# A change to a kernel

A Trainium2 kernel in raw Bass. Each change is traced through the code before it is run; then its result is given, and at the end why.

## The inputs

From the reference program:

~~~python
D_MODEL = 1024
BATCH = 1
SEQ = 1024
DEPTH = 1
CHUNK = 64
Q_BLOCK = 128
SB_HEAD_DIM = 64
SB_WIDTH = D_MODEL // 2
SB_HEADS = SB_WIDTH // SB_HEAD_DIM
GLA_HEADS = 4
GLA_K_WIDTH = D_MODEL // 4
GLA_V_WIDTH = D_MODEL // 2
GLA_KEY_DIM = GLA_K_WIDTH // GLA_HEADS
GLA_VAL_DIM = GLA_V_WIDTH // GLA_HEADS
GLA_RANK = 16
GLA_GATE_TEMP = 16.0
N_BRANCH = 2
EPS = 1e-6
IN_SPLITS = (SB_WIDTH, SB_WIDTH, SB_WIDTH, SB_WIDTH,
             GLA_K_WIDTH, GLA_K_WIDTH, GLA_V_WIDTH, GLA_V_WIDTH,
             GLA_RANK,
             D_MODEL, D_MODEL)
N_IN = 4 * SB_WIDTH + 2 * GLA_K_WIDTH + 2 * GLA_V_WIDTH + GLA_RANK + N_BRANCH * D_MODEL
kernel_name = "stickbreak_gla_gated_hybrid"
_drawn_inputs = setup_inputs
def setup_inputs(seed: int = 0) -> dict:
    key = jax.random.key(seed)
    ks = jax.random.split(key, 12)
    f32 = jnp.float32
    x = jax.random.normal(ks[0], (BATCH, SEQ, D_MODEL), f32)
    g_pre = 1.0 + 0.02 * jax.random.normal(ks[1], (DEPTH, D_MODEL), f32)
    w_in = jax.random.normal(ks[2], (DEPTH, D_MODEL, N_IN), f32) * D_MODEL ** -0.5
    b_gate = 0.01 * jax.random.normal(ks[3], (DEPTH, N_BRANCH * D_MODEL), f32)
    w_alpha_up = jax.random.normal(ks[4], (DEPTH, GLA_RANK, GLA_K_WIDTH), f32) * GLA_RANK ** -0.5
    b_alpha_up = 0.01 * jax.random.normal(ks[5], (DEPTH, GLA_K_WIDTH), f32)
    g_gla_norm = 1.0 + 0.02 * jax.random.normal(ks[6], (DEPTH, GLA_VAL_DIM), f32)
    w_o_sb = jax.random.normal(ks[7], (DEPTH, SB_WIDTH, D_MODEL), f32) * SB_WIDTH ** -0.5
    w_o_gla = jax.random.normal(ks[8], (DEPTH, GLA_V_WIDTH, D_MODEL), f32) * GLA_V_WIDTH ** -0.5
    w_out = jax.random.normal(ks[9], (DEPTH, D_MODEL, D_MODEL), f32) * D_MODEL ** -0.5
    g_final = 1.0 + 0.02 * jax.random.normal(ks[10], (D_MODEL,), f32)
    return {"x": x, "g_pre": g_pre, "w_in": w_in, "b_gate": b_gate,
            "w_alpha_up": w_alpha_up, "b_alpha_up": b_alpha_up, "g_gla_norm": g_gla_norm,
            "w_o_sb": w_o_sb, "w_o_gla": w_o_gla, "w_out": w_out, "g_final": g_final}
def setup_inputs(seed=0):
    import zlib
    import numpy as np
    out = dict(_drawn_inputs(seed))
    spreads = {}
    factors = {'g_pre': 3.721,
     'b_gate': 28.864,
     'b_alpha_up': 24.25,
     'g_gla_norm': 23.582,
     'g_final': 8.487}
    for name, (base, spread) in spreads.items():
        noise = np.random.default_rng([zlib.crc32(name.encode()), seed]).standard_normal(out[name].shape)
        drawn = base * np.exp(spread * noise) if base else spread * noise
        out[name] = __import__('jax').numpy.asarray(drawn.astype(out[name].dtype))
    for name, factor in factors.items():
        out[name] = (out[name] * factor).astype(out[name].dtype)
    return out
~~~

## The kernel

This version passes the check below. Parts that the changes do not touch are left out, as marked.

~~~python
from contextlib import ExitStack
import concourse.bass as bass
from concourse import mybir
ALU = mybir.AluOpType
ACT = mybir.ActivationFunctionType
F32 = mybir.dt.float32
F32R = mybir.dt.float32r
BF16 = mybir.dt.bfloat16
I32 = mybir.dt.int32
P = 128
HALF = 512
NEG = -1.0e30
EPS = 1e-6
D = 1024
SEQ = 1024
SBW = D // 2
HD = 64
GKW = D // 4
GVW = D // 2
DV = 128
CH = 64
RANK = 16
KT = D // P
ST = SEQ // P
# ... lines 25 to 38 left out
STACK_STEPS = (9, 14)
SECOND_STEPS = (1, 3)
# ... lines 41 to 43 left out
    steps, at = [], 0
# ... lines 45 to 50 left out
    for step in range(STEPS):
        if step in (1, 2):
# ... lines 53 to 92 left out
NP = 7
PROD_BANK = (0, 1, 2, 3, 0, 2, 3)
# ... lines 95 to 100 stand in the diff
    numbers, at = {}, 0
    for ev in gla_events():
# ... lines 103 to 105 left out
        elif ev[0] == "sc":
# ... lines 107 to 109 left out
TURN = turn_numbers()
ROUNDS = plan_rounds()
RPP = len(ROUNDS)
R0 = 2 * KT
LAST_ROUND = {r[2]: n for n, r in enumerate(ROUNDS) if r[0] == "w"}
def stickbreak_gla_hybrid(nc, x, g_pre, w_in, b_gate, w_alpha_up, b_alpha_up, g_gla_norm,
                          w_o_sb, w_o_gla, w_out, g_final, out):
    x_rows = x[0].rearrange("(t p) d -> t p d", p=P)
    out_rows = out[0].rearrange("(t p) d -> t p d", p=P)
# ... lines 119 to 121 left out
    w_out_v = w_out[0].rearrange("(k p) c -> p k c", p=P)
    with ExitStack() as ctx:
        base = (nc.sbuf_base + 63) // 64 * 64
        K = 1024
        def at(name, kb, shape, dt=F32):
            return nc.alloc_sbuf_tensor_at(name, shape, dt, offset=base + int(kb * K))
# ... lines 128 to 136 left out
        stats = at("stats", 25.75, [P, 64])
        w_up = at("w_up", 27, [P, GKW])
# ... lines 139 to 141 left out
        F = 124
# ... lines 143 to 186 left out
        mT = at("mT", F + 40, [P, KT, SEQ])
# ... lines 188 to 193 left out
        gw_hi = [at(f"gw_hi{j}", kb, [P, 4, P], F32R) for j, kb in enumerate(ITEM_AT)]
        gw_lo = [at(f"gw_lo{j}", kb + 2, [P, 4, P], F32R) for j, kb in enumerate(ITEM_AT)]
# ... lines 196 to 202 left out
        wout_raw = [at(f"wout_raw{c}", kb, [P, 2, HALF]) for c, kb in enumerate(WOUT_AT)]
        wout_hi = [at("wout_hi0", 92, [P, KT, HALF], F32R), at("wout_hi1", 108, [P, KT, HALF], F32R)]
# ... lines 205 to 217 stand in the diff
        tr = [bank("tr0"), bank("tr1")]
        sc = bank("sc", 2)
# ... lines 220 to 226 left out
        ring4 = [sc[:, 0:HALF], sc[:, HALF:2 * HALF], ob[0][:, :], ob[1][:, :]]
        gate_banks = [[pj[0][:, :], pj[1][:, :], tr[0][:, :], tr[1][:, :]], ring4]
        def sem(name):
            return ctx.enter_context(nc.semaphore(name))
# ... lines 231 to 240 left out
        x_normed = sem("x_normed")
# ... lines 242 to 246 left out
        proj_ready = sem("proj_ready")
# ... lines 248 to 256 left out
        tr_ready = sem("tr_ready")
# ... lines 258 to 263 left out
        up_loaded = sem("up_loaded")
# ... lines 265 to 284 left out
        m_ready = sem("m_ready")
# ... lines 286 to 293 left out
        prod_done = sem("prod_done")
        p1_copied = sem("p1_copied")
        comb = sem("comb")
        sig_a = sem("sig_a")
        sig_b = sem("sig_b")
        m_step = sem("m_step")
# ... lines 300 to 302 left out
        wout_loaded = [sem(f"wout_loaded{c}") for c in range(KT)]
        mt_hi = sem("mt_hi")
# ... lines 305 to 310 stand in the diff
        o5_ready = sem("o5_ready")
        o5_free = sem("o5_free")
        ss5 = sem("ss5")
        rstd5 = sem("rstd5")
        y_done = sem("y_done")
        tail_step = sem("tail_step")
        tail_out = sem("tail_out")
        stored = [sem("stored0"), sem("stored1")]
        block = ctx.enter_context(nc.Block())
        N4 = 28
        R3 = R0 + RPP * PAIRS
# ... lines 322 to 333 left out
        def _(sp):
            def load_x(tiles):
                for t in tiles:
                    sp.dma_start(x_t[:, t, :], x_rows[t]).then_inc(x_loaded[t], 16)
            def load(n, col, slot):
                if not isinstance(n, int):
                    col = sp.snap(col)
                if not isinstance(n, int) or n >= 2:
                    sp.wait_ge(lo_done, n - 1)
                sp.dma_start(w_raw[:, slot, :, :], w_in_v[:, :, bass.ds(col, P)])\
                    .then_inc(raw_loaded[slot], 16)
            load_x(range(4))
            load(0, COL_Q, 0)
            load(1, COL_K, 1)
# ... lines 348 to 355 stand in the diff
                for part in (k_hi, k_lo):
                    sp.dma_start(part[e][other, :].bitcast(F32), part[e][own, :].bitcast(F32)).then_inc(twin_done[e], 16)
            def feed(i, col_q, col_k):
                load(4 * i + 6, COL_V + P + P * i, 0)
                twin(1, 4 * i + 4)
                load(4 * i + 7, COL_Z + P + P * i, 1)
# ... lines 362 to 371 stand in the diff
            for n, col in GLA_COL.items():
                load(n, col, n % 2)
# ... lines 374 to 377 left out
            def load_y(n):
                sp.wait_ge(lo_done, n - 1)
                parts = ((0, 0), (0, 1)) if n == 30 else Y_PARTS[n]
                for side, loaded in enumerate((raw_loaded, half_loaded)):
                    u, br = parts[side]
# ... lines 383 to 400 left out
            for n in range(31, Y_LAST + 1):
                if n + 2 <= Y_LAST:
                    load_y(n + 2)
                if n == 36:
                    sp.wait_ge(t_lo, 12)
                    load_graw(0)
                store_y(n)
            sp.wait_ge(item_lo, NP)
            load_graw(1)
            for parity in range(2):
                sp.wait_ge(y_stored[parity], 16 * (Y_BANKS - 4) // 2)
# ... lines 412 to 418 stand in the diff
                sp.wait_ge(item_lo, NP * (v + 1))
                if v + 1 < NP:
# ... lines 421 to 424 left out
                sp.wait_ge(m_step, 3 * v)
                load_back(v)
# ... lines 427 to 453 stand in the diff
            pool.memset(ident_bf[:, :], 0.0).then_inc(const_done, 1)
            pool.memset(mask_neg[:, :], 0.0).then_inc(const_done, 1)
            pool.wait_ge(const_done, 3)
            pool.affine_select(out=ident_bf[:, :], in_=ident_bf[:, :], compare_op=ALU.not_equal, fill=1.0, base=0,
# ... lines 458 to 463 stand in the diff
            pool.memset(sT[:, :, :, :], 0.0).then_inc(const_done, 1)
            pool.wait_ge(const_done, 8)
            pool.affine_select(out=mask8[:, :, :], in_=mask8[:, :, :], compare_op=ALU.is_ge, fill=0.0, base=CH,
                               pattern=[[0, ST], [1, CH]], channel_multiplier=-1).then_inc(const_done, 1)
            pool.wait_ge(const_done, 9)
            pool.affine_select(out=mask8[0:CH, :, :], in_=mask8[0:CH, :, :], compare_op=ALU.is_ge, fill=0.0, base=0,
                               pattern=[[0, ST], [1, CH]], channel_multiplier=-1).then_inc(const_done, 1)
# ... lines 471 to 476 stand in the diff
            pe.wait_ge(vec_loaded, 64)
            pe.transpose(pj[0][:, 0:27], vec_rows[:, :], ident[0:27, 0:27]).then_inc(vec_turned, 1)
            def turn_first(t):
                pe.wait_ge(x_normed, t + 1)
                for k in range(KT - 1):
                    mm = pe.transpose(first7[k][:, P * t:P * t + P], x_t[:, t, P * k:P * k + P], ident[:, :])
                    if t == 3:
                        mm.then_inc(tr_ready, 1)
            def turn_x(rounds):
                for r in rounds:
                    g, k = r // KT, r % KT
                    pe.wait_ge(tr_free, turn_after(r))
                    for t in range(4):
                        if k == 0:
                            pe.wait_ge(x_normed, 4 * g + t + 1)
                        mm = pe.transpose(x_bank(r)[:, P * t:P * t + P],
# ... lines 493 to 749 left out
            def gate_block(v, j):
                bank_of = gate_banks[v % 2][PROD_BANK[j]]
# ... lines 752 to 761 left out
                if v >= 2 and j in (1, 2, 3):
                    pe.wait_ge(comb, 5 * (v - 2) + (1, 4, 5)[j - 1])
                if j == 4:
                    pe.wait_ge(p1_copied, v + 1)
                if j in (5, 6):
                    pe.wait_ge(comb, 5 * v + j - 3)
                pe.wait_ge(item_lo, NP * v + j + 1)
                for k in range(4):
                    for p in range(3):
                        mm = pe.matmul(bank_of, (gw_lo if p == 2 else gw_hi)[j][:, k, :], moving[j][p == 1][:, k, :],
                                       start=(j < 4 and k == 0 and p == 0), stop=(k == 3 and p == 2),
                                       skip_group_check=True)
                mm.then_inc(prod_done, 1)
# ... lines 775 to 801 stand in the diff
            act.sem_inc(gate_free, 2)
            load_small(act)
            act.wait_ge(const_done, 1)
            act.wait_ge(cols_ready, 1)
            act.activation(scratch[:, :], stats[:, 63:64], ACT.Sqrt)
            def row_norms(tiles):
                for t in tiles:
# ... lines 809 to 811 left out
                    act.activation(junk[:, :], x_t[:, t, :], ACT.Square, accum_out=stats[:, t:t + 1])\
                        .then_inc(sq_done, 1)
                    act.wait_ge(sq_done, 2 * t + 1)
                    act.activation(stats[:, 8 + t:9 + t], stats[:, t:t + 1], ACT.Sqrt,
                                   bias=stats[:, 63:64], scale=1.0 / D).then_inc(sq_done, 1)
            def h_high(rounds):
                for r in rounds:
                    g, k = r // KT, r % KT
                    act.wait_ge(tr_ready, r + 1)
                    act.activation(h_hi[:, k, HALF * g:HALF * g + HALF], x_bank(r)[:, :], ACT.Copy,
                                   scale=cols[:, k:k + 1]).then_inc(tr_act, 1)
# ... lines 823 to 836 left out
            def stage_whole(dst, c, h):
                act.wait_ge(proj_ready, c + 1)
                act.wait_ge(proj_free, c)
                lo, mid, hi = HALF * h, HALF * h + 256, HALF * h + HALF
# ... lines 841 to 849 left out
            h_high(range(4))
            high_part(1, 1, 1, None, None)
            h_high(range(4, KT))
            row_norms(range(4, 6))
            act.wait_ge(lr_loaded, 16)
            act.activation(w_lr[:, :, 0:RANK], lr_raw[:, :, :], ACT.Copy).then_inc(lr_split, 1)
            row_norms([6])
            act.wait_ge(raw2_loaded, 16)
            act.activation(w2_hi[:, :, :], w2_raw[:, :, :], ACT.Copy).then_inc(hi_done, 1)
            row_norms([7])
# ... lines 860 to 876 stand in the diff
                act.activation(scratch[:, :], stats[:, 63:64], ACT.Sigmoid)
                for step in range(STEPS):
                    if step < 16:
                        keys = (step % 8 + 1) * P
                        act.wait_ge(scores_ready, 16 * i + step + 1)
                        act.activation(surv[:, step % 2, 0:keys], sc[:, 0:keys], ACT.Sigmoid, scale=-HD ** -0.5)
                        act.activation(beta[:, step % 2, 0:keys], sc[:, 0:keys], ACT.Sigmoid, scale=HD ** -0.5)\
                            .then_inc(sig_done, 1)
                    for n, r in enumerate(ROUNDS):
                        if r[0] == "v" and r[1] == step:
                            act.wait_ge(tr_ready, RPP * i + R0 + n + 1)
# ... lines 888 to 892 left out
                    if step in STACK_STEPS and not last:
                        part = STACK_STEPS.index(step)
# ... lines 895 to 1080 left out
            for v in range(NP):
# ... lines 1082 to 1099 left out
                act.activation(gates2[:, 1, HALF:SEQ], gates2[:, 1, HALF:SEQ], ACT.Sigmoid,
                               bias=cols[:, 17 + v:18 + v]).then_inc(sig_b, 1)
                if v + 1 < NP:
                    high_item(v + 1, 3)
                act.wait_ge(prod_done, NP * v + 5)
                act.activation(gates2[:, 0, 0:HALF], gate_banks[v % 2][0], ACT.Sigmoid,
                               bias=cols[:, 9 + v:10 + v]).then_inc(sig_a, 1)
# ... lines 1107 to 1111 left out
                act.wait_ge(comb, 5 * v + 4)
                act.activation(gates2[:, 0, HALF:SEQ], gates2[:, 0, HALF:SEQ], ACT.Sigmoid,
# ... lines 1114 to 1151 stand in the diff
            dve.sem_inc(o_free, 2)
            dve.memset(stats[:, 63:64], EPS).then_inc(cols_ready, 1)
# ... lines 1154 to 1156 left out
            dve.tensor_tensor_scan(ramp[:, 1, :], ramp[:, 0, :], ramp[:, 0, :], 0.0, ALU.mult, ALU.add)\
# ... lines 1158 to 1177 left out
            def h_low(rounds):
                for r in rounds:
                    g, k = r // KT, r % KT
                    hs = slice(HALF * g, HALF * g + HALF)
                    dve.wait_ge(tr_act, r + 1)
                    dve.scalar_tensor_tensor(out=h_lo[:, k, hs], in0=x_bank(r)[:, :], scalar=cols[:, k:k + 1],
                                             in1=h_hi[:, k, hs].bitcast(F32), op0=ALU.mult, op1=ALU.subtract)\
                        .then_inc(tr_free, 1)
# ... lines 1186 to 1209 left out
            h_low(range(4, KT))
            norm_rows(range(4, 6))
            dve.wait_ge(lr_split, 1)
            dve.tensor_tensor(w_lr[:, :, RANK:2 * RANK], lr_raw[:, :, :], w_lr[:, :, 0:RANK].bitcast(F32),
                              ALU.subtract).then_inc(lr_split, 1)
            norm_rows([6])
            dve.wait_ge(hi_done, 3)
            dve.tensor_tensor(w2_lo[:, :, :], w2_raw[:, :, :], w2_hi[:, :, :].bitcast(F32),
                              ALU.subtract).then_inc(lo_done, 1)
            norm_rows([7])
# ... lines 1220 to 1235 stand in the diff
                for step in range(STEPS):
                    if step < 16:
# ... lines 1238 to 1240 left out
                        dve.tensor_tensor_scan(s[:, ::-1], s[:, ::-1], s[:, ::-1], 1.0, ALU.mult, ALU.bypass)\
                            .then_inc(scan_done, 1)
                        dve.wait_ge(scan_done, 16 * i + step + 1)
                        dve.tensor_tensor(beta[:, step % 2, 0:keys], beta[:, step % 2, 0:keys],
                                          surv[:, step % 2, 1:keys + 1], ALU.mult).then_inc(w_ready, 1)
                    for n, r in enumerate(ROUNDS):
# ... lines 1247 to 1252 left out
                    if step in SECOND_STEPS:
                        part = SECOND_STEPS.index(step)
                        stack(1, part, 4 * i + 2 + part)
                    if step in STACK_STEPS and not last:
                        part = STACK_STEPS.index(step)
# ... lines 1258 to 1520 left out
            for v in range(NP):
# ... lines 1522 to 1558 left out
                dve.wait_ge(prod_done, NP * v + 6)
                dve.tensor_tensor(s_a2, s_b1, banks[2], ALU.add).then_inc(comb, 1)
                if v + 1 == NP:
                    wout_low(4)
                dve.wait_ge(sig_a, 2 * v + 2)
                dve.wait_ge(back_loaded, 32 * v + 32)
                dve.tensor_tensor(mT[:, KT - 2 - v, :], s_a, y_back[:, 0, :], ALU.mult).then_inc(m_step, 1)
# ... lines 1566 to 1575 stand in the diff
                dve.tensor_tensor(s_b[:, hs], s_b[:, hs], y_back[:, 1, hs], ALU.mult).then_inc(m_step, 1)
                dve.wait_ge(m_step, 3 * NP - 2 + done)
                dve.tensor_tensor(mT[:, 0, hs], mT[:, 0, hs], s_b[:, hs], ALU.add).then_inc(m_step, 1)
# ... lines 1579 to 1620 stand in the diff
def kernel(**inputs):
    import numpy as np
# ... lines 1623 to 1626 left out
    for name in _INS:
        a = np.ascontiguousarray(inputs[name])
        arrays[f"in_{name}"] = a
        args.append(nc.dram_tensor(f"in_{name}", a.shape, mybir.dt.from_np(a.dtype), kind="ExternalInput").ap())
    args.append(nc.dram_tensor("out_y", (1, SEQ, D), F32, kind="ExternalOutput").ap())
# ... lines 1632 to 1634 left out
~~~

## The check

Each version is built for the chip and then run in the instruction-level simulator with its race detector on. The run must end, and the outputs must be finite and agree with the reference within bounds. A version can fail by a data race, a semaphore race, a deadlock, NaN or inf, wrong values, a read of memory that it has not written, or a refusal by the build. The simulator fills memory that was never written with NaN and refuses most reads of bytes that still belong to an earlier tile.

## Change 1, to the kernel above

~~~diff
--- before.py
+++ after.py
@@ -95,6 +95,7 @@
 Y_PARTS = {31: ((1, 0), (2, 0)), 32: ((3, 0), (4, 0)), 33: ((5, 0), (6, 0)), 34: ((7, 0), (7, 1)),
            35: ((1, 1), (2, 1)), 36: ((3, 1), (4, 1)), 37: ((5, 1), (6, 1))}
 Y_LAST = 37
+OP_STEPS = 9
 Y_SB_BANKS = 18
 Y_BANKS = 32
 def turn_numbers():
@@ -205,13 +206,26 @@
         wout_lo = [at("wout_lo0", 28, [P, KT, HALF], F32R), at("wout_lo1", 44, [P, KT, HALF], F32R)]
         m_hi = [at("m_hi0", F, [P, KT, P], F32R), at("m_hi1", F + 8, [P, KT, P], F32R)]
         m_lo = [at("m_lo0", F + 4, [P, KT, P], F32R), at("m_lo1", F + 12, [P, KT, P], F32R)]
-        x_res = at("x_res", F + 20, [P, 2, D])
-        y_row = at("y_row", F + 32, [P, 2, D])
-        y_out = at("y_out", 8, [P, 2, D])
+        TW_AT = ((92, 28), (60, 68), (76, 84), (F + 20, F + 32))
+        tw = [[at(f"tw{i}_{part}", kb, [P, 4, HALF], F32R) for part, kb in enumerate(pair)]
+              for i, pair in enumerate(TW_AT)]
+        OUT_AT = (F + 16, F + 28, 0, 4, F, F + 4, F + 8)
+        om_hi = [at(f"om_hi{o}", kb, [P, 4, P], F32R) for o, kb in enumerate(OUT_AT)]
+        om_lo = [at(f"om_lo{o}", kb + 2, [P, 4, P], F32R) for o, kb in enumerate(OUT_AT)]
+        os3 = at("os3", F + 80, [P, 4, P])
+        os2 = at("os2", F + 12, [P, 4, P])
+        o_sum = at("o_sum", F + 14, [P, HALF])
+        x_res = at("x_res", 8, [P, 4, D])
         g_fin = at("g_fin", F + 72, [P, D])
         junk5 = at("junk5", F + 76, [P, D])
         g_fin_row = at("g_fin_row", 4, [1, D])
         y_dram = nc.dram_tensor("y_scratch", (NP, 2, P, SEQ), F32, kind="Internal").ap()
+        w_dram = nc.dram_tensor("w_scratch", (2, 4, P, 4, HALF), F32, kind="Internal").ap()
+        wrow = [at("wrow0", 104, [P, 2, D]), at("wrow1", 112, [P, 2, D])]
+        wsum = [at(f"wsum{k}", kb, [P, 4, HALF]) for k, kb in enumerate((F + 52, F + 68.125, F + 16, F + 52))]
+        wsum_h = [at(f"wsum_h{k}", kb, [P, 4, HALF], F32R) for k, kb in enumerate((F + 8, F + 40, F + 8, 108))]
+        wsum_l = [at(f"wsum_l{k}", kb, [P, 4, HALF], F32R)
+                  for k, kb in enumerate((F + 52, F + 68.125, F + 16, 100))]
         def bank(name, n=1):
             return ctx.enter_context(nc.psum_tensor(name, [P, n * HALF], F32))
         pj = [bank("pj0"), bank("pj1")]
@@ -305,6 +319,18 @@
         mt_lo = sem("mt_lo")
         wout_h = sem("wout_h")
         wout_l = sem("wout_l")
+        wrow_loaded = [sem("wrow_loaded0"), sem("wrow_loaded1")]
+        wsum_done = sem("wsum_done")
+        wsum_hi = sem("wsum_hi")
+        wsum_lo = sem("wsum_lo")
+        wsum_stored = [sem(f"wsum_stored{n}") for n in range(5)]
+        tw_loaded = [sem(f"tw_loaded{n}") for n in range(4)]
+        os_ready = sem("os_ready")
+        om_high = sem("om_high")
+        om_low = sem("om_low")
+        out_prod = sem("out_prod")
+        pair_step = sem("pair_step")
+        u2_copied = sem("u2_copied")
         fin_loaded = sem("fin_loaded")
         fin_bc = sem("fin_bc")
         xr_loaded = [sem("xr_loaded0"), sem("xr_loaded1")]
@@ -348,8 +374,18 @@
             load_x(range(4, 8))
             sp.dma_start(w2_raw[:, :, :], w_in_v[:, :, COL_V:COL_V + P]).then_inc(raw2_loaded, 16)
             sp.dma_start(lr_raw[:, :, :], w_in_v[:, :, COL_LR:COL_LR + RANK]).then_inc(lr_loaded, 16)
-            for c in range(8):
-                sp.dma_start(w_up[RANK * c:RANK * (c + 1), :], w_alpha_up[0]).then_inc(up_loaded, 16)
+            def load_wrow(k):
+                if k >= 2:
+                    sp.wait_ge(wsum_done, 4 * (k - 2) + 4)
+                sp.dma_start(wrow[k % 2][:, :, :], w_out_v[:, k::4, :]).then_inc(wrow_loaded[k % 2], 16)
+            def store_wsum(part, k):
+                if part == 0:
+                    sp.wait_ge(wsum_hi, 2 * k + 2)
+                else:
+                    sp.wait_ge(wsum_lo, 2 * k + 2)
+                sp.dma_start(w_dram[part, :, :, k, :].rearrange("t p c -> p t c"),
+                             (wsum_l if part else wsum_h)[k][:, :, :].bitcast(F32))\
+                    .then_inc(wsum_stored[4 if k == 3 and part else k], 16)
             def twin(e, stacks):
                 own, other = slice(HD * e, HD * e + HD), slice(HD * (1 - e), HD * (1 - e) + HD)
                 sp.wait_ge(stack_ready, stacks)
@@ -362,10 +398,23 @@
                 load(4 * i + 8, col_q, 0)
                 twin(0, 4 * i + 6)
                 load(4 * i + 9, col_k, 1)
+            load_wrow(0)
+            load_wrow(1)
             load(3, COL_Z, 1)
             load(4, COL_Q + P, 0)
+            for c in range(8):
+                sp.dma_start(w_up[RANK * c:RANK * (c + 1), :], w_alpha_up[0]).then_inc(up_loaded, 16)
+            load_wrow(2)
+            load_wrow(3)
+            for k in range(3):
+                for part in range(2):
+                    store_wsum(part, k)
             twin(0, 2)
             load(5, COL_K + P, 1)
+            for part in range(2):
+                store_wsum(part, 3)
+            for n, stores in enumerate((32, 32, 32, 16, 16)):
+                sp.wait_ge(wsum_stored[n], stores)
             with sp.Fori(0, PAIRS - 2) as i:
                 feed(i, COL_Q + 2 * P + P * i, COL_K + 2 * P + P * i)
             feed(PAIRS - 2, COL_GQ, COL_GK)
@@ -412,7 +461,7 @@
             sp.wait_ge(y_ready, Y_BANKS)
             load_back(0)
             def load_wout(c):
-                e, kk = c // 4, 2 * (c % 4)
+                e, kk = 1 - c // 4, 2 * (c % 4)
                 sp.dma_start(wout_raw[c][:, :, :], w_out_v[:, kk:kk + 2, e * HALF:(e + 1) * HALF])\
                     .then_inc(wout_loaded[c], 16)
             for v in range(1, NP):
@@ -427,27 +476,45 @@
             sp.wait_ge(prod_done, NP * (NP - 1) + 3)
             for c in range(3, KT):
                 load_wout(c)
-            def store(t):
-                for e in range(2):
-                    es = slice(HALF * e, HALF * e + HALF)
-                    sp.wait_ge(y_done, 2 * t + e + 1)
-                    sp.dma_start(out_rows[t][:, es], y_out[:, t % 2, es]).then_inc(stored[t % 2], 16)
+            def load_tw(n):
+                for part in range(2):
+                    sp.dma_start(tw[n][part][:, :, :].bitcast(F32), w_dram[part, n]).then_inc(tw_loaded[n], 16)
+            def load_res(p):
+                for side in range(2):
+                    sp.dma_start(x_res[:, 2 * (p % 2) + side, :], x_rows[2 * p + side]).then_inc(xr_loaded[p % 2], 16)
+            def store(p, side, done):
+                sp.wait_ge(y_done, done)
+                sp.dma_start(out_rows[2 * p + side], x_res[:, 2 * (p % 2) + side, :]).then_inc(stored[p % 2], 16)
             sp.wait_ge(wout_l, 3)
             sp.dma_start(g_fin_row[0:1, :], g_final.rearrange("(a d) -> a d", a=1)).then_inc(fin_loaded, 16)
-            for t in range(ST):
-                if t >= 2:
-                    sp.wait_ge(o5_free, 2 * (t - 2) + 2)
-                else:
-                    sp.wait_ge(prod_done, NP * NP)
-                sp.dma_start(x_res[:, t % 2, :], x_rows[t]).then_inc(xr_loaded[t % 2], 16)
-                if t >= 1:
-                    store(t - 1)
+            sp.wait_ge(prod_done, NP * NP - 1)
+            load_tw(2)
+            sp.wait_ge(m_step, 3 * NP + 2)
+            load_res(0)
+            sp.wait_ge(prod_done, NP * NP)
+            load_tw(3)
+            sp.wait_ge(wout_l, KT)
+            load_tw(1)
+            sp.wait_ge(o5_ready, 2)
+            load_tw(0)
+            load_res(1)
+            store(0, 0, 1)
+            store(0, 1, 2)
+            sp.wait_ge(stored[0], 32)
+            load_res(2)
+            store(1, 1, 3)
+            store(1, 0, 4)
+            sp.wait_ge(stored[1], 32)
+            load_res(3)
+            store(2, 1, 5)
+            store(2, 0, 6)
+            store(3, 1, 7)
             sp.wait_ge(tail_out, 1)
-            sp.dma_start(out_rows[ST - 1][:, 0:HALF], y_out[:, 1, 0:HALF]).then_inc(stored[1], 16)
-            sp.wait_ge(y_done, 2 * ST - 1)
-            sp.dma_start(out_rows[ST - 1][:, HALF:D], y_out[:, 1, HALF:D]).then_inc(stored[1], 16)
-            for s in stored:
-                sp.wait_ge(s, 16 * ST)
+            sp.dma_start(out_rows[ST - 2][:, 0:HALF], x_res[:, 2, 0:HALF]).then_inc(stored[1], 16)
+            sp.wait_ge(y_done, ST)
+            sp.dma_start(out_rows[ST - 2][:, HALF:D], x_res[:, 2, HALF:D]).then_inc(stored[1], 16)
+            sp.wait_ge(stored[0], 64)
+            sp.wait_ge(stored[1], 80)
         @block.gpsimd
         def _(pool):
             pool.memset(surv[:, :, :], 1.0).then_inc(const_done, 1)
@@ -458,6 +525,21 @@
                                pattern=[[-1, P]], channel_multiplier=1).then_inc(const_done, 1)
             pool.affine_select(out=mask_neg[:, :], in_=mask_neg[:, :], compare_op=ALU.is_gt, fill=NEG,
                                base=0, pattern=[[-1, P]], channel_multiplier=1).then_inc(const_done, 1)
+            pool.wait_ge(x_normed, ST)
+            for k in range(4):
+                top, low = wrow[k % 2][:, 0, :], wrow[k % 2][:, 1, :]
+                ts = wsum[k]
+                pool.wait_ge(wrow_loaded[k % 2], 16 * (k // 2) + 16)
+                if k == 2:
+                    pool.wait_ge(tr_ready, R0)
+                if k == 3:
+                    pool.wait_ge(wsum_stored[0], 32)
+                pool.tensor_tensor(ts[:, 0, :], top[:, HALF:D], top[:, 0:HALF], ALU.subtract).then_inc(wsum_done, 1)
+                pool.tensor_tensor(ts[:, 2, :], low[:, HALF:D], top[:, HALF:D], ALU.subtract).then_inc(wsum_done, 1)
+                pool.wait_ge(wsum_done, 4 * k + 1)
+                pool.tensor_tensor(ts[:, 1, :], low[:, HALF:D], ts[:, 0, :], ALU.subtract).then_inc(wsum_done, 1)
+                pool.wait_ge(wsum_done, 4 * k + 3)
+                pool.tensor_tensor(ts[:, 3, :], low[:, 0:HALF], ts[:, 1, :], ALU.subtract).then_inc(wsum_done, 1)
             pool.wait_ge(g_done, 8 * PAIRS)
             pool.memset(mask8[:, :, :], 1.0).then_inc(const_done, 1)
             pool.memset(reset[:, :], 1.0).then_inc(const_done, 1)
@@ -471,6 +553,23 @@
             pool.memset(reset[:, 0:SEQ:CH], 0.0).then_inc(const_done, 1)
             pool.wait_ge(fin_loaded, 16)
             pool.partition_broadcast(g_fin[:, :], g_fin_row[0:1, :], P).then_inc(fin_bc, 1)
+            pool.wait_ge(m_ready, 2)
+            pool.wait_ge(m_step, 3 * NP + 2)
+            for p in range(1, 4):
+                a, b = slice(2 * P * p, 2 * P * p + P), slice(2 * P * p + P, 2 * P * p + 2 * P)
+                o11, o21, o12, o22 = mT[:, 4:KT, a], mT[:, 4:KT, b], mT[:, 0:4, a], mT[:, 0:4, b]
+                if p > 1:
+                    pool.wait_ge(om_low, NP * (p - 2) + 6)
+                pool.tensor_tensor(os3[:, :, :], o11, o21, ALU.subtract).then_inc(os_ready, 1)
+                pool.wait_ge(os_ready, 4 * (p - 1) + 1)
+                pool.tensor_tensor(o21, o21, o22, ALU.add).then_inc(os_ready, 1)
+                pool.wait_ge(os_ready, 4 * (p - 1) + 2)
+                if p == 1:
+                    pool.wait_ge(o5_ready, 4)
+                pool.tensor_tensor(os2[:, :, :], o21, o11, ALU.subtract).then_inc(os_ready, 1)
+                pool.wait_ge(os_ready, 4 * (p - 1) + 3)
+                pool.wait_ge(om_low, NP * (p - 1) + 1)
+                pool.tensor_tensor(o12, o12, os2[:, :, :], ALU.subtract).then_inc(os_ready, 1)
         @block.tensor
         def _(pe):
             pe.wait_ge(ident_ready, 5)
@@ -775,27 +874,56 @@
             for v in range(NP):
                 for j in range(NP):
                     gate_block(v, j)
-            for t in range(ST):
-                for e in range(2):
-                    c = 2 * t + e
-                    if c >= 4:
-                        pe.wait_ge(o5_free, c - 3)
-                    elif c == 0:
-                        pe.wait_ge(comb, 5 * (NP - 1))
-                        pe.wait_ge(sig_a, 2 * (NP - 1))
-                    for u in range(KT):
-                        k = KT - 1 - u
-                        if t == 0 and u % 2 == 0:
-                            pe.wait_ge(wout_l, 4 * e + u // 2 + 1)
-                        if c == 0 and k in (0, KT - 1):
-                            pe.wait_ge(mt_lo, 1 if k else 2)
-                        if t and e == 0 and u == 0:
-                            pe.wait_ge(mt_lo, t + 2)
-                        for p in range(3):
-                            mm = pe.matmul(ring4[c % 4], (m_lo if p == 2 else m_hi)[t % 2][:, k, :],
-                                           (wout_lo if p == 1 else wout_hi)[e][:, u, :],
-                                           start=(u == 0 and p == 0), stop=(u == KT - 1 and p == 2))
-                    mm.then_inc(o5_ready, 1)
+            for c in range(4):
+                t, e, part = c % 2, 1 - c // 2, c // 2
+                if c == 0:
+                    pe.wait_ge(comb, 5 * (NP - 1))
+                    pe.wait_ge(sig_a, 2 * (NP - 1))
+                if c == 1:
+                    pe.wait_ge(mt_lo, 3)
+                for u in range(KT):
+                    k = KT - 1 - u
+                    if t == 0 and u % 2 == 0:
+                        pe.wait_ge(wout_l, 4 * part + u // 2 + 1)
+                    if c == 0 and k in (0, KT - 1):
+                        pe.wait_ge(mt_lo, 1 if k else 2)
+                    for p in range(3):
+                        mm = pe.matmul(ring4[c], (m_lo if p == 2 else m_hi)[t][:, k, :],
+                                       (wout_lo if p == 1 else wout_hi)[part][:, u, :],
+                                       start=(u == 0 and p == 0), stop=(u == KT - 1 and p == 2))
+                mm.then_inc(o5_ready, 1)
+            w11 = (wout_hi[1][:, 0:4, :], wout_lo[1][:, 0:4, :])
+            w21 = (wout_hi[1][:, 4:KT, :], wout_lo[1][:, 4:KT, :])
+            w22 = (wout_hi[0][:, 4:KT, :], wout_lo[0][:, 4:KT, :])
+            wt1, wt2, wt3, wt4 = [(hi[:, :, :], lo[:, :, :]) for hi, lo in tw]
+            out_moving = [w21, wt4, w11, wt1, wt2, wt3, w22]
+            OUT_BANK = (0, 3, 1, 2, 1, 3, 2)
+            READ_BY = {4: 3, 5: 2, 6: 4}
+            TW_OF = {1: 3, 3: 0, 4: 1, 5: 2}
+            def out_block(p, o):
+                done = OP_STEPS * (p - 1)
+                if o == 0 and p == 1:
+                    pe.wait_ge(comb, 5 * NP)
+                    pe.wait_ge(sig_a, 2 * NP)
+                if o == 0 and p == 2:
+                    pe.wait_ge(o5_free, 4)
+                if o == 0 and p == 3:
+                    pe.wait_ge(pair_step, OP_STEPS)
+                if o in READ_BY:
+                    pe.wait_ge(pair_step, done + READ_BY[o])
+                if p == 1 and o in TW_OF:
+                    pe.wait_ge(tw_loaded[TW_OF[o]], 32)
+                pe.wait_ge(om_low, NP * (p - 1) + o + 1)
+                bank_of = gate_banks[(p + 1) % 2][OUT_BANK[o]]
+                for j in range(4):
+                    for q in range(3):
+                        mm = pe.matmul(bank_of, (om_lo if q == 2 else om_hi)[o][:, 3 - j, :],
+                                       out_moving[o][q == 1][:, j, :], start=(o < 4 and j == 0 and q == 0),
+                                       stop=(j == 3 and q == 2), skip_group_check=True)
+                mm.then_inc(out_prod, 1)
+            for p in range(1, 4):
+                for o in range(NP):
+                    out_block(p, o)
         @block.scalar
         def _(act):
             act.sem_inc(sig_done, 1)
@@ -860,17 +988,37 @@
             stage(stage_q, 0, 0, 0)
             stage(stage_k, 1, 0, 1)
             h_high(range(KT, KT + 3))
+            def wsum_high(k, half):
+                hs = slice(2 * half, 2 * half + 2)
+                act.wait_ge(wsum_done, 4 * k + 4)
+                if k == 2:
+                    act.wait_ge(wsum_stored[0], 32)
+                act.activation(wsum_h[k][:, hs, :], wsum[k][:, hs, :], ACT.Copy).then_inc(wsum_hi, 1)
             lr_quarters(0)
-            h_high(range(KT + 3, R0))
+            h_high([KT + 3])
+            wsum_high(0, 0)
+            h_high([KT + 4])
+            wsum_high(0, 1)
+            h_high(range(KT + 5, R0))
             stage(v_t, 2, 0, 0)
+            for half in range(2):
+                wsum_high(1, half)
             stage(stage_q, 3, 1, 1)
+            for half in range(2):
+                wsum_high(2, half)
             stage(stage_k, 4, 1, 0)
             act.wait_ge(proj_free, 5)
+            act.wait_ge(wsum_stored[1], 32)
             for part in range(2):
                 stack(0, part)
             high_part(3, 1, 2, proj_ready, 5)
+            wsum_high(3, 0)
             stage(v_t, 5, 1, 1)
+            wsum_high(3, 1)
             lr_quarters(1)
+            act.wait_ge(wsum_lo, 8)
+            act.wait_ge(wsum_stored[2], 32)
+            act.wait_ge(wsum_stored[3], 16)
             def pair(i, last):
                 plan = plan_projection()
                 dsts = [None, stage_q, stage_k, v_t]
@@ -1114,38 +1262,83 @@
                                bias=cols[:, 9 + v:10 + v]).then_inc(sig_a, 1)
                 if v + 1 < NP:
                     high_item(v + 1, 5)
-            def split_m(t):
-                if t >= 2:
-                    act.wait_ge(o5_ready, 2 * (t - 2) + 2)
-                else:
-                    act.wait_ge(wout_l, 4)
-                act.activation(m_hi[t % 2][:, :, :], mT[:, :, P * t:P * t + P], ACT.Copy).then_inc(mt_hi, 1)
             finish_b(NP - 1)
             split_m0(1)
+            act.wait_ge(prod_done, NP * (NP - 1) + 4)
+            act.wait_ge(wout_l, 4)
+            act.activation(m_hi[1][:, :, :], mT[:, :, P:2 * P], ACT.Copy).then_inc(mt_hi, 1)
             wout_high(6)
             wout_high(7)
-            for t in range(ST - 1):
-                split_m(t + 1)
-                act.wait_ge(o5_free, 2 * t + 2)
-                act.activation(junk5[:, :], y_row[:, t % 2, :], ACT.Square, accum_out=stats[:, 48 + t % 2:49 + t % 2])\
+            def out_source(p, o):
+                a, b = slice(2 * P * p, 2 * P * p + P), slice(2 * P * p + P, 2 * P * p + 2 * P)
+                return (mT[:, 0:4, a], mT[:, 0:4, b], mT[:, 4:KT, a], mT[:, 4:KT, b], os2[:, :, :], os3[:, :, :],
+                        mT[:, 0:4, a])[o]
+            def high_out(p, o):
+                if p == 1:
+                    if o < 3:
+                        act.wait_ge(prod_done, NP * NP)
+                        act.wait_ge(m_step, 3 * NP + 2)
+                    if o == 3:
+                        act.wait_ge(fin_bc, 1)
+                    if o >= 4:
+                        act.wait_ge(o5_ready, 4 if o == 6 else 3)
+                else:
+                    act.wait_ge(out_prod, NP * (p - 2) + o + 1)
+                if o >= 3:
+                    act.wait_ge(os_ready, 4 * (p - 1) + (2, 3, 1, 4)[o - 3])
+                act.activation(om_hi[o][:, :, :], out_source(p, o), ACT.Copy).then_inc(om_high, 1)
+            def square(n, row):
+                act.activation(junk5[:, :], x_res[:, row, :], ACT.Square, accum_out=stats[:, 48 + n % 2:49 + n % 2])\
                     .then_inc(ss5, 1)
-                act.wait_ge(ss5, 2 * t + 1)
-                act.activation(stats[:, 50 + t % 2:51 + t % 2], stats[:, 48 + t % 2:49 + t % 2], ACT.Sqrt,
+                act.wait_ge(ss5, 2 * n + 1)
+                act.activation(stats[:, 50 + n % 2:51 + n % 2], stats[:, 48 + n % 2:49 + n % 2], ACT.Sqrt,
                                bias=stats[:, 63:64], scale=1.0 / D).then_inc(ss5, 1)
-            done = 2 * ST - 2
-            act.wait_ge(o5_free, 2 * ST - 1)
-            act.activation(junk5[:, 0:HALF], y_row[:, 1, 0:HALF], ACT.Square, accum_out=stats[:, 54:55])\
+            def copy_u2(p):
+                act.wait_ge(out_prod, NP * (p - 1) + 5)
+                act.wait_ge(pair_step, OP_STEPS * (p - 1))
+                act.activation(o_sum[:, :], gate_banks[(p + 1) % 2][1], ACT.Copy).then_inc(u2_copied, 1)
+            for o in range(4):
+                high_out(1, o)
+            act.wait_ge(o5_free, 3)
+            square(0, 0)
+            high_out(1, 5)
+            act.wait_ge(o5_free, 4)
+            square(1, 1)
+            high_out(1, 4)
+            high_out(1, 6)
+            for p in range(1, 3):
+                row, done = 2 * (p % 2), OP_STEPS * (p - 1)
+                for o in range(4):
+                    high_out(p + 1, o)
+                copy_u2(p)
+                for o in range(4, NP - 1):
+                    high_out(p + 1, o)
+                act.wait_ge(pair_step, done + 8)
+                square(2 * p, row + 1)
+                high_out(p + 1, NP - 1)
+                act.wait_ge(pair_step, done + 9)
+                square(2 * p + 1, row)
+            done, ss = 2 * OP_STEPS, 12
+            act.wait_ge(pair_step, done + 3)
+            act.activation(junk5[:, 0:HALF], x_res[:, 2, 0:HALF], ACT.Square, accum_out=stats[:, 54:55])\
                 .then_inc(ss5, 1)
-            act.wait_ge(o5_free, 2 * ST)
-            act.activation(junk5[:, HALF:D], y_row[:, 1, HALF:D], ACT.Square, accum_out=stats[:, 55:56])\
+            copy_u2(3)
+            act.wait_ge(pair_step, done + 8)
+            act.wait_ge(ss5, ss + 1)
+            act.activation(junk5[:, :], x_res[:, 3, :], ACT.Square, accum_out=stats[:, 48:49]).then_inc(ss5, 1)
+            act.wait_ge(ss5, ss + 2)
+            act.activation(stats[:, 50:51], stats[:, 48:49], ACT.Sqrt, bias=stats[:, 63:64], scale=1.0 / D)\
+                .then_inc(ss5, 1)
+            act.wait_ge(pair_step, done + 9)
+            act.activation(junk5[:, HALF:D], x_res[:, 2, HALF:D], ACT.Square, accum_out=stats[:, 55:56])\
                 .then_inc(ss5, 1)
             act.wait_ge(tail_step, 1)
-            act.wait_ge(ss5, done + 2)
+            act.wait_ge(ss5, ss + 4)
             act.activation(stats[:, 51:52], stats[:, 55:56], ACT.Sqrt, bias=stats[:, 56:57], scale=1.0 / D)\
                 .then_inc(ss5, 1)
             act.wait_ge(rstd5, ST)
             act.wait_ge(tail_step, 2)
-            act.activation(y_out[:, 1, 0:HALF], y_out[:, 1, 0:HALF], ACT.Copy, scale=stats[:, 53:54])\
+            act.activation(x_res[:, 2, 0:HALF], x_res[:, 2, 0:HALF], ACT.Copy, scale=stats[:, 53:54])\
                 .then_inc(tail_out, 1)
         @block.vector
         def _(dve):
@@ -1220,16 +1413,35 @@
             stage(stage_q, 0, 0, 0)
             stage(stage_k, 1, 0, 1)
             h_low(range(KT, KT + 3))
+            def wsum_low(k, half):
+                hs = slice(2 * half, 2 * half + 2)
+                dve.wait_ge(wsum_hi, 2 * k + half + 1)
+                dve.tensor_tensor(wsum_l[k][:, hs, :], wsum[k][:, hs, :], wsum_h[k][:, hs, :].bitcast(F32),
+                                  ALU.subtract).then_inc(wsum_lo, 1)
             lr_quarters(0)
-            h_low(range(KT + 3, R0))
+            h_low(range(KT + 3, KT + 5))
+            wsum_low(0, 0)
+            h_low([KT + 5])
+            wsum_low(0, 1)
+            h_low(range(KT + 6, R0))
             stage(v_t, 2, 0, 0)
+            for half in range(2):
+                wsum_low(1, half)
             stage(stage_q, 3, 1, 1)
+            for half in range(2):
+                wsum_low(2, half)
             stage(stage_k, 4, 1, 0)
+            dve.wait_ge(wsum_stored[1], 32)
             for part in range(2):
                 stack(0, part, part)
             low_part(3, 1)
             stage(v_t, 5, 1, 1)
+            dve.wait_ge(proj_ready, 6)
+            for half in range(2):
+                wsum_low(3, half)
             lr_quarters(1)
+            dve.wait_ge(wsum_stored[2], 32)
+            dve.wait_ge(wsum_stored[3], 16)
             dve.wait_ge(const_done, 1)
             def pair(i, last):
                 plan = plan_projection()
@@ -1566,10 +1778,6 @@
                 if v + 1 < NP:
                     low_item(v + 1, 5)
                 last_block(v)
-            def split_m(t):
-                dve.wait_ge(mt_hi, t + 2)
-                dve.tensor_tensor(m_lo[t % 2][:, :, :], mT[:, :, P * t:P * t + P], m_hi[t % 2][:, :, :].bitcast(F32),
-                                  ALU.subtract).then_inc(mt_lo, 1)
             def merge_last(h, done):
                 hs = slice(HALF * h, HALF * h + HALF)
                 dve.wait_ge(sig_b, 2 * NP - h)
@@ -1579,42 +1787,100 @@
             merge_last(1, 1)
             merge_last(0, 3)
             split_m0(1)
+            def row_sum(c):
+                t, e = c % 2, 1 - c // 2
+                es = slice(HALF * e, HALF * e + HALF)
+                dve.wait_ge(o5_ready, c + 1)
+                dve.tensor_tensor(x_res[:, t, es], ring4[c], x_res[:, t, es], ALU.add).then_inc(o5_free, 1)
+            def out_source(p, o):
+                a, b = slice(2 * P * p, 2 * P * p + P), slice(2 * P * p + P, 2 * P * p + 2 * P)
+                return (mT[:, 0:4, a], mT[:, 0:4, b], mT[:, 4:KT, a], mT[:, 4:KT, b], os2[:, :, :], os3[:, :, :],
+                        mT[:, 0:4, a])[o]
+            def low_out(p, o, nth):
+                dve.wait_ge(om_high, NP * (p - 1) + nth + 1)
+                dve.tensor_tensor(om_lo[o][:, :, :], out_source(p, o), om_hi[o][:, :, :].bitcast(F32), ALU.subtract)\
+                    .then_inc(om_low, 1)
+            def norm_row(n, row):
+                dve.wait_ge(ss5, 2 * n + 2)
+                if n >= 2:
+                    dve.wait_ge(y_done, n - 1)
+                dve.reciprocal(stats[:, 52 + n % 2:53 + n % 2], stats[:, 50 + n % 2:51 + n % 2]).then_inc(rstd5, 1)
+                dve.wait_ge(rstd5, n + 1)
+                dve.scalar_tensor_tensor(out=x_res[:, row, :], in0=x_res[:, row, :],
+                                         scalar=stats[:, 52 + n % 2:53 + n % 2], in1=g_fin[:, :],
+                                         op0=ALU.mult, op1=ALU.mult).then_inc(y_done, 1)
+            dve.wait_ge(mt_hi, 3)
+            dve.tensor_tensor(m_lo[1][:, :, :], mT[:, :, P:2 * P], m_hi[1][:, :, :].bitcast(F32), ALU.subtract)\
+                .then_inc(mt_lo, 1)
             for c in range(5, KT):
                 wout_low(c)
+            dve.wait_ge(xr_loaded[0], 32)
+            row_sum(0)
+            for o in range(2):
+                low_out(1, o, o)
+            row_sum(1)
+            for o in range(2, 4):
+                low_out(1, o, o)
+            row_sum(2)
+            row_sum(3)
+            low_out(1, 4, 5)
+            low_out(1, 5, 4)
+            low_out(1, 6, 6)
             dve.wait_ge(fin_bc, 1)
-            done = 2 * ST - 2
-            def row_sum(t, e):
-                c, es = 2 * t + e, slice(HALF * e, HALF * e + HALF)
-                dve.wait_ge(o5_ready, c + 1)
-                dve.tensor_tensor(y_row[:, t % 2, es], ring4[c % 4], x_res[:, t % 2, es], ALU.add).then_inc(o5_free, 1)
-            for t in range(ST - 1):
-                split_m(t + 1)
-                dve.wait_ge(xr_loaded[t % 2], 16 * (t // 2 + 1))
-                for e in range(2):
-                    row_sum(t, e)
-                dve.wait_ge(ss5, 2 * t + 2)
-                dve.reciprocal(stats[:, 52 + t % 2:53 + t % 2], stats[:, 50 + t % 2:51 + t % 2]).then_inc(rstd5, 1)
-                dve.wait_ge(rstd5, t + 1)
-                if t >= 2:
-                    dve.wait_ge(stored[t % 2], 32 * (t // 2))
-                for e in range(2):
-                    es = slice(HALF * e, HALF * e + HALF)
-                    dve.scalar_tensor_tensor(out=y_out[:, t % 2, es], in0=y_row[:, t % 2, es],
-                                             scalar=stats[:, 52 + t % 2:53 + t % 2], in1=g_fin[:, es],
-                                             op0=ALU.mult, op1=ALU.mult).then_inc(y_done, 1)
-            dve.wait_ge(xr_loaded[1], 16 * ST // 2)
-            row_sum(ST - 1, 0)
-            dve.wait_ge(ss5, done + 1)
-            dve.tensor_scalar(stats[:, 56:57], stats[:, 54:55], 1.0 / D, EPS, ALU.mult, ALU.add).then_inc(tail_step, 1)
-            dve.wait_ge(stored[1], 32 * (ST // 2 - 1))
-            dve.wait_ge(o5_free, 2 * ST - 1)
-            dve.tensor_tensor(y_out[:, 1, 0:HALF], y_row[:, 1, 0:HALF], g_fin[:, 0:HALF], ALU.mult)\
-                .then_inc(tail_step, 1)
-            row_sum(ST - 1, 1)
-            dve.wait_ge(ss5, done + 3)
+            norm_row(0, 0)
+            norm_row(1, 1)
+            for p in range(1, 4):
+                row, done = 2 * (p % 2), OP_STEPS * (p - 1)
+                banks = gate_banks[(p + 1) % 2]
+                lo, hi = slice(0, HALF), slice(HALF, D)
+                xa1, xa2, xb1, xb2 = (x_res[:, row, lo], x_res[:, row, hi], x_res[:, row + 1, lo], x_res[:, row + 1, hi])
+                def gather(prods, step, out, in0, in1, op, after):
+                    dve.wait_ge(out_prod, NP * (p - 1) + prods)
+                    if after:
+                        dve.wait_ge(pair_step, done + after)
+                    dve.tensor_tensor(out, in0, in1, op).then_inc(pair_step, 1)
+                def next_low(o):
+                    if p < 3:
+                        low_out(p + 1, o, o)
+                if p > 1:
+                    norm_row(2 * p - 2, 2 * ((p - 1) % 2) + 1)
+                    norm_row(2 * p - 1, 2 * ((p - 1) % 2))
+                dve.wait_ge(xr_loaded[p % 2], 32 * (p // 2 + 1))
+                gather(1, 1, xa1, banks[0], xa1, ALU.add, 0)
+                gather(2, 2, xb2, xb2, banks[3], ALU.subtract, 0)
+                next_low(0)
+                next_low(1)
+                gather(3, 3, xa1, banks[1], xa1, ALU.add, 1)
+                next_low(2)
+                gather(4, 4, xb2, banks[2], xb2, ALU.add, 2)
+                if p == 3:
+                    dve.wait_ge(ss5, 13)
+                    dve.tensor_scalar(stats[:, 56:57], stats[:, 54:55], 1.0 / D, EPS, ALU.mult, ALU.add)\
+                        .then_inc(tail_step, 1)
+                    dve.tensor_tensor(xa1, xa1, g_fin[:, 0:HALF], ALU.mult).then_inc(tail_step, 1)
+                next_low(3)
+                gather(5, 5, xa2, banks[1], xa2, ALU.add, 0)
+                next_low(4)
+                if p > 1:
+                    dve.wait_ge(pair_step, done)
+                dve.wait_ge(u2_copied, p)
+                gather(6, 6, o_sum[:, :], o_sum[:, :], banks[3], ALU.add, 0)
+                gather(6, 7, xb1, xb1, o_sum[:, :], ALU.add, 6)
+                gather(6, 8, xb2, xb2, o_sum[:, :], ALU.add, 6)
+                next_low(5)
+                gather(7, 9, xa2, banks[2], xa2, ALU.add, 5)
+                next_low(6)
+            dve.wait_ge(ss5, 15)
+            dve.wait_ge(y_done, 5)
+            dve.reciprocal(stats[:, 52:53], stats[:, 50:51]).then_inc(rstd5, 1)
+            dve.wait_ge(rstd5, ST - 1)
+            dve.scalar_tensor_tensor(out=x_res[:, 3, :], in0=x_res[:, 3, :], scalar=stats[:, 52:53], in1=g_fin[:, :],
+                                     op0=ALU.mult, op1=ALU.mult).then_inc(y_done, 1)
+            dve.wait_ge(ss5, 17)
+            dve.wait_ge(y_done, 6)
             dve.reciprocal(stats[:, 53:54], stats[:, 51:52]).then_inc(rstd5, 1)
             dve.wait_ge(rstd5, ST)
-            dve.scalar_tensor_tensor(out=y_out[:, 1, HALF:D], in0=y_row[:, 1, HALF:D], scalar=stats[:, 53:54],
+            dve.scalar_tensor_tensor(out=x_res[:, 2, HALF:D], in0=x_res[:, 2, HALF:D], scalar=stats[:, 53:54],
                                      in1=g_fin[:, HALF:D], op0=ALU.mult, op1=ALU.mult).then_inc(y_done, 1)
 _INS = ["x", "g_pre", "w_in", "b_gate", "w_alpha_up", "b_alpha_up", "g_gla_norm",
         "w_o_sb", "w_o_gla", "w_out", "g_final"]
~~~

### Trace

1. Hunks in order.
   - `OP_STEPS = 9`.
   - New SBUF names: `tw`, `om_hi/lo`, `os3`, `os2`, `o_sum`, a four-row `x_res`, `wrow`, `wsum*`. New DRAM `w_dram`. Twenty or so new semaphores.
   - SP: `load_wrow`, `store_wsum`, the `w_up` loads later, column halves swapped in `load_wout`, a new tail.
   - Pool: weight sums early, activation sums late.
   - PE: rows 0 and 1 directly into `ring4`, then `out_block` for p=1..3.
   - ACT and DVE: high/low splits, gathers, norms.

2. Is the seven-product algebra right? `w_out_v[:, k::4, :]` gives top = block k and low = block k+4. So ts0 = B12-B11 = T1, ts2 = B22-B12 = T3, ts1 = B22-T1 = T2, ts3 = B21-T2 = -T4. `e = 1 - c // 4` puts the right columns in `wout_hi[0]`, so `w11`, `w21` (index 1) and `w22` (index 0) are named correctly. Index `3 - j` on mT[4:8] gives k=7-j, matching u=j. Pool forms os3 = A11-A21, S1 = A21+A22, S2 = S1-A11, S4 = A12-S2.

3. Gathers: `xb2, xb2, banks[3], ALU.subtract` looks like the wrong output. Bank 3 holds X = A22(B21-T2), and o=5 later accumulates S3·T3 onto it. o_sum = U2 + P7 + X is C21, added to xb1 and to xb2. The early subtraction cancels X in xb2, leaving U2+P7+P5 = C22. xa1 = P2+P1; xa2 gets U2, then bank 2 = P5+P3. The values are right.

4. Accumulation: o=0..3 start banks 0,3,1,2 and o=4,5,6 add to 1,3,2 with no start. Each bank has one start per p. `READ_BY` holds o=4 for step 3, o=5 for step 2, o=6 for step 4, so partial sums are read before being added to. For p=2, `o5_free` 4 frees `ring4`; for p=3, `pair_step` 9 frees the first set.

5. Early sums, buffer reuse. wsum[3] shares F+52 with wsum[0] and its low part; Pool waits `wsum_stored[0], 32`, both parts. wsum_h[2] shares F+8 with wsum_h[0]; ACT waits the same count. wsum_h[3] at 108..116 crosses both wrow buffers, but `wsum_done` 16 means Pool has finished them. wsum_l[3] at 100..108 follows wsum_hi 7. The other low parts are in place, after the high half. What else lives at 100..120 and at F+8..F+76 is in left-out lines.

6. DRAM scratch: stores add 32 to semaphores 0..2 and 16 each to 3 and 4. SP waits (32,32,32,16,16) before going on, so the later `load_tw` reads landed bytes. Cycle test: SP's stores for k=0..2 need wsum_lo 6, which DVE reaches before `stack`. `twin(0, 2)` follows, then `load(5)` needs the low part of 3, which DVE issues after the stack. No cycle appears.

7. Tail layout. tw0 at 92..100 and 28..36 covers the first halves of wout_hi0 and wout_lo0, read by c=0,1; SP waits `o5_ready, 2`. The second halves, w22, survive. tw3 covers F+20..28 and F+32..40, after prod_done 49 and m_step 3·7+2=23. om4, om5, om6 lie over m_hi0, m_lo0, m_hi1: ACT waits o5_ready 3, 3 and 4. os2 and o_sum lie over m_lo1: Pool waits o5_ready 4. om3 lies over `g_fin_row`; `fin_bc` is awaited. os3 ends at F+82 = 206 KiB above the base; the base is not printed.

8. Split counters. For p=1 ACT's order is 0,1,2,3,5,4,6, and DVE asks `low_out(1, 4, 5)` (om_high 6) then `low_out(1, 5, 4)`. DVE produces lows in o order, so PE's om_low o+1 is right. Pool at p=2 waits om_low 6, at p=3 om_low 13: both os buffers have been read. The A12 overwrite waits om_low 1, 8, 15. `os_ready` waits (2,3,1,4) match Pool's issue order.

9. Cycle test at p=1. DVE gather 2, then low 0 of p=2 needs high 0, which needs out_prod 1. Gather 3 gives PE step 3 for o=4. ACT reaches copy_u2 after highs 0..3. High 5 needs out_prod 6 and the square needs pair_step 8; DVE gives 8 before asking for low 5. High 6 follows the square and out_prod 7. p=2 repeats this, with xr_loaded[0]=64 after stored[0]=32 and both first rows stored. p=3 needs xr_loaded[1]=64 after y_done 4, given in p=3's opening norms. It moves.

10. Final counts. Squares leave ss5=12; then 13 half, 14 row, 15 sqrt, 16 half, 17 sqrt. DVE waits 13, 15, 17. rstd5 ends 7, 8; y_done 6, 7, 8. stored[0] = 64 and stored[1] = 32+16+32 = 80. Scaling xa1 by g_fin follows ACT's square of it (ss5 13); ACT's last scale waits tail_step 2 and rstd5 8.

11. Does anything order ACT and DVE on U2's bank? `copy_u2` waits out_prod 5 and reads bank 1; gather 5 waits the same out_prod and reads bank 1. Neither waits for the other; `u2_copied` guards only gather 6. The Trainium skill's PSUM page says two engines on one bank and quadrant collide, reads included. Both are reads with unchanged data, so no value is at stake for a detector that orders reads against writes; a strict bank detector would object.

12. Overlays for moved reads: m_hi[1] waits prod_done 46 and wout_l 4, and DVE's m_lo[1] waits mt_hi 3, after the first splits. tw2 at 76..92 is loaded after prod_done 48 alone; the holders of those bytes are left out. x_res rows 2,3 at 16..24 KiB load after o5_ready 2, past all gate work.

13. Forecast: algebra, counters and visible overlays close, which points to a pass. The riskiest new access is the unordered pair of reads on bank 1; no line orders them. The o5 accumulation onto bank 3 is closed by `READ_BY`. Next come the overlays in left-out lines. If the version fails, a bank conflict or overlay race is the likeliest first.

Verdict before the run: it passes the check (chance of passing: 69 in 100).

### Result

The version failed with a data race.

~~~text
PsumBankConflict: PSUM bank conflict (core 0): Activation READ(pj1) and the earlier DVE READ(pj1) both use PSUM bank 1, partitions 0-31, and nothing orders them: the earlier instruction is DVE instruction #761 and engine Activation is only synchronized with DVE instructions through #757.
Prior Instruction I-7432 : DVE TensorTensor wait:S[out_prod]>=5 out=[dt.float32@x_res_182_set+2560:[[4096, 128], [1, 512]]] in=[dt.float32@pj1_set:[[512, 128], [1, 512]], dt.float32@x_res_182_set+2560:[[4096, 128], [1, 512]]] op=AluOpType.add  update:S[pair_step]++1
Current Instruction I-5909 : ACT Activation wait:S[pair_step]>=0 out=[dt.float32@o_sum_181_set:[[512, 128], [1, 512]]] in=[dt.float32@pj1_set:[[512, 128], [1, 512]], 0, 1, 0] func=ActivationFunctionType.Copy  update:S[u2_copied]++1
~~~

## Trying a fix

Step 11 found this fault: the Activation READ of `pj1` is `copy_u2(1)`, and the earlier DVE READ, instruction #761, is gather 5, waiting only for `out_prod` 5. Activation is ordered through #757 only. Awaiting `u2_copied` before gather 5 orders both reads for every `p`.

~~~diff
--- before.py
+++ after.py
@@ -1860,9 +1860,9 @@
                     dve.tensor_tensor(xa1, xa1, g_fin[:, 0:HALF], ALU.mult).then_inc(tail_step, 1)
                 next_low(3)
+                dve.wait_ge(u2_copied, p)
                 gather(5, 5, xa2, banks[1], xa2, ALU.add, 0)
                 next_low(4)
                 if p > 1:
                     dve.wait_ge(pair_step, done)
-                dve.wait_ge(u2_copied, p)
                 gather(6, 6, o_sum[:, :], o_sum[:, :], banks[3], ALU.add, 0)
                 gather(6, 7, xb1, xb1, o_sum[:, :], ALU.add, 6)
~~~

The copy now completes before gather 5 reads the bank. No cycle appears: `copy_u2(p)` needs `out_prod` 7(p-1)+5, which needs gather 3, and the highs 0 to 3 ahead of it need nothing from gather 5. At p=3 it needs pair step 3 and the square that DVE already awaits. No count changes. A hidden fault in the last two pairs or a left-out overlay remains possible, but the tail's printed counters close. Chance of passing: 87 in 100.

The patched version passed the check.

The run confirms that awaiting `u2_copied` before gather 5 closes the reported conflict and that the check ends with agreeing outputs; the patched version was not run on a chip. It cures the fault for every `p`, since `copy_u2` holds the only ACT reads of PSUM in the new tail. It gives up only the freedom of gather 5 to run beside or before the copy. The forecast's mention of left-out overlays was a guess.

## Why change 1 failed

The rule comes from the check: two unordered reads of one PSUM bank in the same partitions by different engines are refused. Before the change ACT squared `y_row` in SBUF, and DVE alone read `ring4` in the tail.

A chip would likely be harmed too (not run). The Trainium skill's PSUM page measured ScalarE-read against VectorE-read raising `PSUM_COLLISION`, mostly with wrong data, and here both await one `out_prod` increment.

The trace in hindsight. Step 11 found the exact pair, then let it go with "Both are reads with unchanged data, so no value is at stake for a detector that orders reads against writes". The kind of detector was assumed. The PSUM page it had just cited counts reads against reads, and says colliding readers mostly get wrong data, so values were at stake.

Step 13 repeated the mistake: it called this pair the riskiest access, wrote "no line orders them", and still forecast a pass. The patched version needed only the existing `u2_copied` wait moved up.

Step 9 misplaced one event: it said that `y_done` 4 is "given in p=3's opening norms". The calls `norm_row(0, 0)` and `norm_row(1, 1)` give `y_done` 1 and 2, the opening norms of `p=2` give 3 and 4, and those of `p=3` give 5 and 6. The load that `p=3` waits for is therefore released one pair earlier, and the finding of no cycle stands.

To carry over. When a change has ScalarE and VectorE both access the same PSUM bank in the same 32-partition quadrant, look for a wait, or a chain of waits, that orders the two accesses; read against read counts as a collision too.
